# A change to a kernel

A Trainium2 kernel in raw Bass. Each change is traced through the code before it is run; then its result is given, and at the end why.

## The inputs

From the reference program:

~~~python
D_MODEL = 1024
BATCH = 1
SEQ = 256
DEPTH = 2
DEC_BATCH = 8
DEC_SEQ = 8
PAST_LEN = 2048
PAGE_SIZE = 128
RET_HEADS = 8
RET_DK = D_MODEL // 2 // RET_HEADS
RET_DV = 2 * RET_DK
RET_CHUNK = 128
MOBA_HEADS = 8
MOBA_HD = D_MODEL // 2 // MOBA_HEADS
MOBA_BLOCK = 256
MOBA_TOPK = 3
MOBA_QCHUNK = 128
ROPE_THETA = 10000.0
D_INNER = 2 * D_MODEL
SSM_HEAD_DIM = 64
SSM_HEADS = D_INNER // SSM_HEAD_DIM
SSM_GROUPS = 8
D_STATE = 128
CONV_W = 4
CONV_DIM = D_INNER + 2 * SSM_GROUPS * D_STATE
SSD_CHUNK = 128
MOE_GROUPS = 4
MOE_EXPERTS_PER_GROUP = 4
N_EXPERTS = MOE_GROUPS * MOE_EXPERTS_PER_GROUP
MOE_TOPK = 2
EXPERT_FF = D_MODEL // 2
MOE_TOKEN_BLOCK = 1024
NORM_EPS = 1e-6
EVEN_IN = 2 * RET_HEADS * RET_DK + 2 * RET_HEADS * RET_DV + 3 * MOBA_HEADS * MOBA_HD
EVEN_OUT = RET_HEADS * RET_DV + MOBA_HEADS * MOBA_HD
ODD_IN = D_INNER + CONV_DIM + SSM_HEADS
F32 = jnp.float32
kernel_name = "hybrid_retention_moba_ssd_hmoe_step"
~~~

The reference program's inputs, by name, type and shape:

~~~text
x_prompt: float32 [1, 256, 1024]
x_sample: float32 [8, 8, 1024]
state_ret: float32 [1, 8, 8, 64, 128]
cache_k: float32 [1, 160, 128, 8, 64]
cache_v: float32 [1, 160, 128, 8, 64]
page_table: int32 [8, 16]
state_ssm: float32 [1, 8, 32, 64, 128]
state_conv: float32 [1, 8, 3, 4096]
norm_mix: float32 [2, 1024]
norm_ffn: float32 [2, 1024]
w_in_even: float32 [1, 1024, 4608]
w_out_even: float32 [1, 1536, 1024]
q_norm: float32 [1, 64]
k_norm: float32 [1, 64]
w_in_odd: float32 [1, 1024, 6176]
conv_w: float32 [1, 4, 4096]
conv_b: float32 [1, 4096]
dt_bias: float32 [1, 32]
a_log: float32 [1, 32]
d_skip: float32 [1, 32]
ssd_norm: float32 [1, 2048]
w_out_odd: float32 [1, 2048, 1024]
w_router_group: float32 [2, 1024, 4]
w_router_expert: float32 [2, 1024, 16]
w_expert_gate: float32 [2, 16, 1024, 512]
w_expert_up: float32 [2, 16, 1024, 512]
w_expert_down: float32 [2, 16, 512, 1024]
~~~

## The kernel

This version passes the check below. Parts that the changes do not touch are left out, as marked.

~~~python
from contextlib import ExitStack
import numpy as np
import concourse.bass as bass
from concourse import mybir
F32 = mybir.dt.float32
I32 = mybir.dt.int32
ALU = mybir.AluOpType
ACT = mybir.ActivationFunctionType
AX_X = mybir.AxisListType.X
P = 128
D_MODEL, SEQ, DEC_BATCH, DEC_SEQ, PAST_LEN, PAGE = 1024, 256, 8, 8, 2048, 128
KC = D_MODEL // P
# ... lines 13 to 29 left out
CAP = 96
ST = CAP // 32
# ... lines 32 to 35 left out
def shape_constants():
# ... lines 37 to 65 left out
    before = np.broadcast_to(np.arange(8)[None, :] < np.arange(8)[:, None], (P, 8, 8))
    out = dict(cos=cos, sin=sin, dmat=dmat, kdec=by_tile(kdec), qdec=qdec, stdec=stdec, bmask=bmask, maskp=maskp,
               masks=masks, before=before, causal=ok, earlier=np.triu(np.ones((P, P)), 1),
               number=(CAP * np.arange(N_EXPERTS) + 1)[None, :].repeat(P, 0), ident=np.eye(P), ones=np.ones((P, P)))
    return {k: np.ascontiguousarray(v).astype(f) for k, v in out.items()}
class Own:
    def __init__(self, eng, sem, start=0):
        self.eng, self.sem, self.base, self.n, self.others = eng, sem, start, 0, []
# ... lines 74 to 80 left out
        for sem, value in self.others:
# ... lines 82 to 91 left out
def build(nc, d):
    with ExitStack() as ctx:
# ... lines 94 to 96 left out
        def sem(name):
            if name not in sems:
                sems[name] = ctx.enter_context(nc.semaphore(name))
            return sems[name]
# ... lines 101 to 157 left out
        def load_slot(sp, s, src, cols=None):
            k = src.shape[0] // P
            dst = ring[:, s, 0:k * src.shape[1]].rearrange("p (k n) -> p k n", k=k)
            sp.dma_start(dst, src.rearrange("(k p) n -> p k n", p=P)).then_inc(sem(f"slot{s}_loaded"), 16)
        def slot_loaded(pe, s, use):
            pe.wait_ge(sem(f"slot{s}_loaded"), 16 * use)
        def even_weights(sp):
            for n, c in enumerate(EVEN_COLS):
                if n >= N_SLOTS:
                    sp.wait_ge(sem("proj_done"), 3 * (n - N_SLOTS + 1))
                load_slot(sp, n % N_SLOTS, d["w_in_even"][0][:, c:c + 512])
        def norm_act(act, own, k, ready):
            ready(act)
            own.step_to(act.activation(sq_all, hT[:, :, :].rearrange("p a b -> p (a b)"), ACT.Square), sem("norm_sq"), k + 1)
            act.wait_ge(sem("norm_sum"), k + 1)
            own.step_to(act.activation(rs_all, bank[0][:, 0:NT], ACT.Sqrt, bias=eps[:, :], scale=1.0 / D_MODEL),
                       sem("norm_root"), k + 1)
        def norm_pe(pe, k):
            pe.wait_ge(sem("norm_sq"), k + 1)
            for c in range(KC):
                mm = pe.matmul(bank[0][:, 0:NT], ones[:, :], sq_all[:, NT * c:NT * c + NT], start=(c == 0), stop=(c == KC - 1))
            mm.then_inc(sem("norm_sum"), 1)
        def norm_dve(dve, own, k, gain):
            own(dve.memset(xnT[:, :, NT:NTP], 0.0))
            dve.wait_ge(sem("norm_root"), k + 1)
            own(dve.reciprocal(rs_all, rs_all))
            own.settle()
            for c in range(KC):
                ins = dve.scalar_tensor_tensor(out=xnT[:, c, 0:NT], in0=hT[:, c, :], scalar=gain[:, c:c + 1],
                                               in1=rs_all, op0=ALU.mult, op1=ALU.mult)
                if c < KC - 1:
                    own(ins)
            own.step_to(ins, sem("xn_ready"), k + 1)
        def transpose_x_pe(pe):
            pe.wait_ge(sem("x_loaded"), 48)
            pe.wait_ge(sem("consts_loaded"), 16 * N_CONSTS)
            for c in range(KC):
                for t, n in ((0, P), (1, P), (2, NS)):
                    mm = pe.transpose(bank[c][:, P * t:P * t + n], x_tok[0:n, t, P * c:P * c + P], ident[0:n, 0:n])
                mm.then_inc(sem("x_turned"), 1)
        def transpose_x_dve(dve, own):
            for c in range(KC):
                dve.wait_ge(sem("x_turned"), c + 1)
                own.step_to(dve.tensor_copy(hT[:, c, :], bank[c][:, 0:NT]), sem("h_ready"), c + 1)
            own.settle()
        PROJ_BANKS = 4
        def even_proj_pe(pe):
            pe.wait_ge(sem("xn_ready"), 1)
            idx = 0
            for n in range(7):
                slot_loaded(pe, n % N_SLOTS, n // N_SLOTS + 1)
                for t in range(3):
                    if idx >= PROJ_BANKS:
                        pe.wait_ge(sem("proj_taken"), idx - PROJ_BANKS + 1)
                    b = bank[1 + idx % PROJ_BANKS]
                    for k in range(KC):
                        mm = pe.matmul(b[:, :], xnT[:, k, P * t:P * t + P], slot_k[n % N_SLOTS][:, k, :],
                                       start=(k == 0), stop=(k == KC - 1))
                    mm.then_inc(sem("proj_done"), 1)
                    idx += 1
            for c in range(8):
                n = 7 + c // 4
                slot_loaded(pe, n % N_SLOTS, n // N_SLOTS + 1)
                pe.wait_ge(sem("proj_taken"), idx - PROJ_BANKS + 1)
                b = bank[1 + idx % PROJ_BANKS]
                for k in range(KC):
                    mm = pe.matmul(b[:, 0:NT], slot_k[n % N_SLOTS][:, k, P * (c % 4):P * (c % 4) + P], xnT[:, k, 0:NT],
                                   start=(k == 0), stop=(k == KC - 1))
                mm.then_inc(sem("proj_done"), 1)
                idx += 1
        def even_proj_act(act, own):
            dests = [(q_tok[x], 0) for x in ("rq", "rk", "mq", "mk", "mv", "rv")] + [(q_tok["rv"], 512)]
            roots = {2: 0, 3: 1}
            idx = 0
            for n, (dst, c0) in enumerate(dests):
                for t in range(3):
                    act.wait_ge(sem("proj_done"), idx + 1)
                    own.step_to(act.copy(dst[:, t, c0:c0 + 512], bank[1 + idx % PROJ_BANKS][:, :]), sem("proj_taken"), idx + 1)
                    idx += 1
            for i in range(2):
# ... lines 238 to 244 stand in the diff
                idx += 1
        def heads(x):
            return x.rearrange("p t (h e) -> p t h e", h=HEADS)
        def even_rope_dve(dve, own):
            H2 = HD // 2
            over = lambda table: table.unsqueeze(2).to_broadcast([P, 3, HEADS, table.shape[2]])
            def rope(x, k):
                xh, a, b = heads(x), heads(rope_a), heads(rope_b)
                own.settle()
                own(dve.tensor_tensor(a, xh, over(cos[:, :, :]), ALU.mult))
                own(dve.tensor_tensor(b[:, :, :, 0:H2], xh[:, :, :, H2:HD], over(sin[:, :, 0:H2]), ALU.mult))
                own(dve.tensor_tensor(b[:, :, :, H2:HD], xh[:, :, :, 0:H2], over(sin[:, :, H2:HD]), ALU.mult))
                own.settle()
                own.step_to(dve.tensor_tensor(x, rope_a, rope_b, ALU.add), sem("roped"), k)
            def head_sums(x, i):
                own.settle()
                own(dve.tensor_tensor(rope_a, x, x, ALU.mult))
                own.settle()
                own.step_to(dve.tensor_reduce(small[:, 24 * i:24 * i + 24].rearrange("p (t h) -> p t h", t=3),
                                             heads(rope_a), AX_X, ALU.add), sem("qk_sums"), i + 1)
                own.settle()
            def qk_norm(x, i, gain):
                dve.wait_ge(sem("qk_roots"), i + 1)
                r = small[:, 24 * i:24 * i + 24]
                own(dve.reciprocal(r, r))
                own.settle()
                own(dve.tensor_tensor(heads(x), heads(x), r.rearrange("p (t h) -> p t h", t=3).unsqueeze(3)
                                      .to_broadcast([P, 3, HEADS, HD]), ALU.mult))
                own.settle()
                own(dve.tensor_tensor(heads(x), heads(x), gain[:, :].unsqueeze(1).unsqueeze(1)
                                      .to_broadcast([P, 3, HEADS, HD]), ALU.mult))
            dve.wait_ge(sem("proj_taken"), 3)
            rope(q_tok["rq"], 1)
            dve.wait_ge(sem("proj_taken"), 6)
            rope(q_tok["rk"], 2)
            dve.wait_ge(sem("proj_taken"), 9)
            head_sums(q_tok["mq"], 0)
            dve.wait_ge(sem("proj_taken"), 12)
            head_sums(q_tok["mk"], 1)
            qk_norm(q_tok["mq"], 0, qg)
            rope(q_tok["mq"], 3)
            qk_norm(q_tok["mk"], 1, kg)
            rope(q_tok["mk"], 4)
            own.step_to(dve.tensor_tensor(q_dec[0:NS, :].rearrange("p (h e) -> p h e", h=HEADS),
                                         heads(q_tok["rq"])[0:NS, 2, :, :],
                                         qdec[:, :].unsqueeze(2).to_broadcast([NS, HEADS, HD]), ALU.mult), sem("roped"), 5)
            own.settle()
        TURNS = [("rq", j) for j in range(4)] + [("rk", j) for j in range(4)] + [("mq", j) for j in range(4)] \
            + [("dec", 0)] + [("mk", j) for j in range(4)]
        TURN_OF = {"rq": (1, rqT), "rk": (2, rkT), "mq": (3, mqT), "mk": (4, mkT)}
        def even_turn_pe(pe):
            for r, (x, j) in enumerate(TURNS):
                if r >= 2:
                    pe.wait_ge(sem("turn_taken"), r - 1)
                b = bank[5 + r % 2]
                if x == "dec":
                    pe.wait_ge(sem("roped"), 5)
                    for jj in range(4):
                        mm = pe.transpose(b[:, NS * jj:NS * jj + NS], q_dec[0:NS, P * jj:P * jj + P], ident[0:NS, 0:NS])
                else:
                    pe.wait_ge(sem("roped"), 5)
                    for t, n in ((0, P), (1, P), (2, NS)):
                        mm = pe.transpose(b[:, P * t:P * t + n], q_tok[x][0:n, t, P * j:P * j + P], ident[0:n, 0:n])
                mm.then_inc(sem("turned"), 1)
        def even_turn_act(act, own):
            act.wait_ge(sem("proj_done"), 29)
            for r, (x, j) in enumerate(TURNS):
                act.wait_ge(sem("turned"), r + 1)
                b = bank[5 + r % 2]
                if x == "dec":
                    ins = act.copy(qdT, b[:, 0:4 * NS].rearrange("p (j t) -> p j t", j=4))
                else:
                    if x == "mk" and j == 0:
                        act.wait_ge(sem("turned"), 13)
                    ins = act.copy(TURN_OF[x][1][:, j, :], b[:, 0:NT])
                own.step_to(ins, sem("turn_taken"), r + 1)
        def rows(h):
            return slice(HD * (h % 2), HD * (h % 2) + HD)
        def retention_pe(pe):
            rv, rk = q_tok["rv"], q_tok["rk"]
# ... lines 325 to 580 left out
        before = part(2432, 8, 8, of=xn_flat)
# ... lines 582 to 901 left out
        x_in = part(5120, KC, CAP, of=arena), part(5888, KC, CAP, of=arena)
# ... lines 903 to 949 left out
        def gate_rows_act(act, l):
            act.wait_ge(sem("gate_turned"), l + 1)
            act.copy(gate_T[0:16, :], bank[0][0:16, 0:NT]).then_inc(sem("gates_moved"), 1)
            act.wait_ge(sem("gates_moved"), 33 * l + 1)
            act.dma_start(gate_dram[l], gate_T[0:16, :]).then_inc(sem("gates_moved"), 16)
            act.wait_ge(sem("gates_moved"), 33 * l + 17)
            act.dma_start(gates, gate_dram[l].rearrange("e n -> (e n)").rearrange("(a m) -> a m", a=1)
                          .to_broadcast([P, N_EXPERTS * NT]).rearrange("p (e n) -> p e n", e=N_EXPERTS))\
                .then_inc(sem("gates_moved"), 16)
# ... lines 959 to 1070 left out
        def experts_act(act, l):
            def turn(e, par, half, first=False, last=False):
                if not last:
                    for f in range(FC):
                        act.wait_ge(sem("gu_ready"), 4 * e + f + 1 + UP * l)
                        wait_pos(act, "hid_done", 4 * e + f - 1 + UP * l)
                        act.activation(sil[:, f % 2, :], bank[1 + f % 2][:, 0:NT], ACT.Silu).then_inc(sem("sil_done"), 1)
            over_experts(act, None, turn, 0)
# ... lines 1079 to 1102 left out
        def few_pe(pe, l):
            E = N_EXPERTS * l
            def turn_x(e, par):
                pe.wait_ge(sem(f"x{par}_rows"), 128 * l + 16 * (e // 2 + 1))
                for half in range(2):
# ... lines 1108 to 1111 left out
                    for c in range(4):
                        mm = pe.transpose(bank[half][:, CAP * c:CAP * c + CAP], x_rows[0:CAP, par, P * (4 * half + c):P * (4 * half + c) + P],
                                          ident[0:CAP, 0:CAP])
# ... lines 1115 to 1165 left out
        def few_act(act, l):
            E = N_EXPERTS * l
            def load_x(e):
# ... lines 1169 to 1171 left out
                act.dma_start(x_rows[0:CAP, par, :], x_dram[CAP * e:CAP * e + CAP, :]).then_inc(sem(f"x{par}_rows"), 16)
            def take_x(e):
                act.wait_ge(sem("xs_turned"), 2 * (E + e) + 1)
                act.copy(x_in[e % 2][:, 0:4, :], bank[0][:, 0:4 * CAP].rearrange("p (k n) -> p k n", k=4)).then_inc(sem("x_in_a"), 1)
# ... lines 1176 to 1178 left out
            def take_y(e, s):
                n = ST * (E + e) + s
                act.wait_ge(sem("down_done"), DN * l + 8 * e + (3, 6, 8)[s])
                if s < 2:
                    wait_pos(act, f"y{e % 2}_stored", 64 * (8 * l + e // 2))
                act.copy(y_rows[:, e % 2, s, :], bank[6][:, 0:256]).then_inc(sem("y_taken_a"), 1)
            def store_y(e):
                n = ST * (E + e + 1)
                act.wait_ge(sem("y_taken_a"), (n + 1) // 2)
                act.wait_ge(sem("y_taken_d"), n // 2)
                for c in range(4):
                    act.dma_start(y_dram[CAP * e:CAP * e + CAP, 256 * c:256 * c + 256].rearrange("(s r) n -> r s n", s=ST),
                                  y_rows[pair_rows(c), e % 2, :, :]).then_inc(sem(f"y{e % 2}_stored"), 16)
            act.wait_ge(sem("rows_moved"), 192 * l + 96)
            load_x(0)
            load_x(1)
            take_x(0)
            load_x(2)
            for e in range(N_EXPERTS):
                for s in range(ST):
                    silu(e, s)
                if e + 1 < N_EXPERTS:
                    take_x(e + 1)
                if e + 3 < N_EXPERTS:
                    load_x(e + 3)
                for s in range(ST):
                    if (ST * (E + e) + s) % 2 == 0:
                        take_y(e, s)
                store_y(e)
            act.sem_inc(sem("gates_moved"), 33)
            act.sem_inc(sem("sil_done"), UP - ST * N_EXPERTS)
        def few_dve(dve, own, l):
            E = N_EXPERTS * l
            hi, lo = r1[7:9]
            g_hi, g_lo = r1[0:2]
            def step(ins):
                own(ins)
                own.settle()
            def take_x(e):
                dve.wait_ge(sem("xs_turned"), 2 * (E + e) + 2)
                dve.tensor_copy(x_in[e % 2][:, 4:8, :], bank[1][:, 0:4 * CAP].rearrange("p (k n) -> p k n", k=4)).then_inc(sem("gu_done"), 1)
            def hidden(e, s):
                dve.wait_ge(sem("sil_done"), UP * l + ST * e + s + 1)
                dve.tensor_tensor(hid_s[:, s, :], sil_s[:, s, :], bank[2 + s][:, P:2 * P], ALU.mult).then_inc(sem("hid_done"), 1)
            def take_hidden(e):
                dve.wait_ge(sem("hid_turned"), HT * l + e + 1)
                dve.tensor_copy(hid_t, bank[5][:, 0:ST * P].rearrange("p (s n) -> p s n", s=ST)).then_inc(sem("hid_t_set"), 1)
            def take_y(e, s):
                dve.wait_ge(sem("down_done"), DN * l + 8 * e + (3, 6, 8)[s])
                if s < 2:
                    wait_pos(dve, f"y{e % 2}_stored", 64 * (8 * l + e // 2))
                dve.tensor_copy(y_rows[:, e % 2, s, :], bank[7][:, 0:256]).then_inc(sem("y_taken_d"), 1)
            for at, g in ((hi, g_hi), (lo, g_lo)):
                step(dve.tensor_tensor(r16, place, at.to_broadcast([P, 3, 16]), ALU.is_equal))
                step(dve.tensor_tensor(r16, r16, gate_tok, ALU.mult))
                step(dve.tensor_reduce(g, r16, AX_X, ALU.add))
            take_x(0)
            for e in range(N_EXPERTS):
                for s in range(ST):
                    hidden(e, s)
                if e + 1 < N_EXPERTS:
                    take_x(e + 1)
                take_hidden(e)
                for s in range(ST):
                    if (ST * (E + e) + s) % 2 == 1:
                        take_y(e, s)
            dve.sem_inc(sem("acc_done"), DN - KC)
            dve.wait_ge(sem("rows_moved"), 192 * l + 192)
            for t, n in TILES:
                step(dve.tensor_scalar(y_pick[0:n, 0, t, :], y_pick[0:n, 0, t, :], g_hi[0:n, t, :], None, ALU.mult))
                own.step_to(dve.scalar_tensor_tensor(out=y_pick[0:n, 0, t, :], in0=y_pick[0:n, 1, t, :], scalar=g_lo[0:n, t, :],
                                                     in1=y_pick[0:n, 0, t, :], op0=ALU.mult, op1=ALU.add), sem("gu_done"), UP * l + N_EXPERTS + t + 1)
            for c in range(KC):
                dve.wait_ge(sem("hid_turned"), HT * l + N_EXPERTS + c + 1)
                dve.tensor_tensor(hT[:, c, :], hT[:, c, :], bank[c % 4][:, 0:NT], ALU.add).then_inc(sem("acc_done"), 1)
            dve.wait_ge(sem("acc_done"), DN * l + DN)
            own.settle()
            dve.sem_inc(sem("gu_done"), UP - N_EXPERTS - 3)
            dve.sem_inc(sem("hid_done"), UP - ST * N_EXPERTS)
        def moe_pool(pool, l):
# ... lines 1259 to 1265 stand in the diff
                        .then_inc(sem("rows_moved"), 16)
            for par in range(2):
                pool.wait_ge(sem(f"y{par}_stored"), 512 * (l + 1))
            for c in range(2):
                for t, n in TILES:
                    pool.indirect_dma_start(y_pick[0:n, c, t, :], None, y_dram, bass.IndirectOffsetOnAxis(slot_i[0:n, c, t:t + 1], 0))\
                        .then_inc(sem("rows_moved"), 16)
        def moe_pe(pe, l):
# ... lines 1274 to 1280 stand in the diff
                experts_pe(pe, l)
                pe.sem_inc(sem("xs_turned"), 2 * N_EXPERTS)
                pe.sem_inc(sem("hid_turned"), HT)
        def moe_act(act, own, l):
# ... lines 1285 to 1312 stand in the diff
            w = d[["w_expert_gate", "w_expert_up", "w_expert_down"][q]][l][bass.ds(e, 1)].rearrange("a k n -> (a k) n")
            load_slot(sp, 3 * par + q, w)
        def experts_sp(sp, l):
            with sp.Fori(1, N_EXPERTS // 2) as i:
                for par in range(2):
                    e = 2 * i + par
                    sp.wait_ge(sem("gu_ready"), 4 * e - 4 + UP * l)
                    expert_piece(sp, l, e, par, 0)
                    expert_piece(sp, l, e, par, 1)
                    sp.wait_ge(sem("down_done"), 8 * e - 8 + DN * l)
                    expert_piece(sp, l, e, par, 2)
        y_tok = part(0, 3, D_MODEL)
        def finish_pe(pe, ready):
            ready(pe)
            for t, n in ((0, P), (1, P), (2, NS)):
                for half in range(2):
                    b = bank[2 * t + half]
                    for c in range(4):
                        mm = pe.transpose(b[0:n, P * c:P * c + P], hT[:, 4 * half + c, P * t:P * t + n], ident[:, :])
                    mm.then_inc(sem("y_turned"), 1)
        def finish_act(act, own):
            for t, n in ((0, P), (1, P), (2, NS)):
                for half in range(2):
                    act.wait_ge(sem("y_turned"), 2 * t + half + 1)
                    own(act.copy(y_tok[0:n, t, 512 * half:512 * half + 512], bank[2 * t + half][0:n, :]))
                own.settle()
                dst = d["y_prompt"][0][P * t:P * t + P, :] if t < 2 else d["y_sample"].rearrange("b t n -> (b t) n")
                act.dma_start(dst, y_tok[0:n, t, :]).then_inc(sem("y_stored"), 16)
            act.wait_ge(sem("y_stored"), 48)
        half1, half3 = ring[:, 1, SLOT // 2:], ring[:, 3, SLOT // 2:]
        slots45 = ring[:, 4:6, :].rearrange("p a b -> p (a b)")
        RAW = 3 + SEQ + DEC_BATCH * (3 + DEC_SEQ)
        raw = part(0, 4, RAW)
        conv = part(1400, 2, NT)
        xc = part(2040, 2, 4, NT)
        xdt, xtl = part(4600, 3, 256), part(5368, 3, 256)
        b_tok = part(6136, 3, D_STATE)
        cb = part(7544, TRI)
        cs_rows = part(7992, 2, 4, NT)
        wts = part(10552, 4, TRI)
        y_sb, y_sq, y_rs = part(12344, 2, NT), part(12984, 2, NT), part(13624, NT)
        tails = part(14000, 32, 27)
        p_st = part(14864, 2, 256)
        cin_tok = part(9800, 4096)
        dt_v, dt_e, dt_w, dt_l, dt_m, dt, cs, tail, dtl = (part(10552 + 330 * i, NT) for i in range(9))
        b_diag = part(0, 8, D_STATE, of=half1)
        cin = half1[:, 1024:1792].rearrange("p (c r) -> p c r", c=32)
        stT = half3[:, 0:2048].rearrange("p (c b n) -> p c b n", c=2, b=8)
        causal = part(15504, TRI)
        y_cat = part(0, 16, NT, of=slots45)
        stb = [[part(5120, 8, D_STATE, of=slots45), part(6144, 8, D_STATE, of=slots45)],
               [part(7168, 8, D_STATE, of=slots45), part(0, 8, D_STATE, of=cat_flat)]]
        z_s = part(1024, 2, 2, NT, of=cat_flat)
        e_rows = part(2304, 16, NS, of=cat_flat)
        e_last = part(3328, 16, 8, of=cat_flat)
        tok3 = part(3456, 3, 96, of=cat_flat)
        y_in = part(3744, NS, of=cat_flat)
        w_dt = small[:, :].rearrange("p (k n) -> p k n", k=KC)
        cos_flat, sin_flat = (x[:, :, :].rearrange("p a b -> p (a b)") for x in (cos, sin))
        cw = part(0, 32, CONV_W, of=cos_flat)
        cbias = part(128, 32, of=cos_flat)
        skip, gain = part(0, 16, of=sin_flat), part(16, 16, of=sin_flat)
        dtb, alog, aexp = (sin_flat[0:32, 32 + i:33 + i] for i in range(3))
        H = slice(0, SSM_HEADS)
        def odd_setup_pool(pool):
            pool.wait_ge(sem("sm_ready"), 1)
            for dst, src in ((w_dt, d["w_in_odd"][0][:, 6144:6176].rearrange("(k p) n -> p k n", p=P)), (cw, d["conv_w"]),
                             (cbias, d["conv_b"]), (gain, d["ssd_norm"]), (dtb, d["dt_bias"]), (alog, d["a_log"])):
                pool.dma_start(dst, src).then_inc(sem("odd_consts"), 16)
            for g in range(2):
                pool.dma_start(skip[HD * g:HD * g + HD], d["d_skip"][g:g + 1].to_broadcast([HD, 16])).then_inc(sem("odd_consts"), 16)
            pool.wait_ge(sem("acc_done"), DN)
            pool.dma_start(cin_tok[0:24], d["state_conv"][0].rearrange("b r c -> (b r) c")).then_inc(sem("cin_loaded"), 16)
            pool.wait_ge(sem("xn_ready"), 3)
            pool.dma_start(causal, d["c_causal"]).then_inc(sem("odd_consts"), 16)
        ODD_CONSTS = 16 * 8
        def odd_weights(sp, g, par):
            for s, cols in ((2 * par, ((0, 256, 256), (2048, 256, 256))), (2 * par + 1, ((4096, 128, 128), (5120, 128, 128)))):
                width = cols[0][2] * 2
                dst = ring[:, s, 0:KC * width].rearrange("p (k n) -> p k n", k=KC)
# ... lines 1393 to 1794 left out
                dve.wait_ge(sem("yi_done"), s + 1)
                b, y = bank[6 + c], y_sb[:, c, :]
                own(dve.tensor_tensor(y_in, b[:, NT:NT + NS], e_rows[:, bass.ds(2 * s + c, 1), :].rearrange("p a n -> p (a n)"), ALU.mult))
                own.step_to(dve.scalar_tensor_tensor(out=y, in0=xc[:, par, c, :], scalar=skip[:, bass.ds(2 * s + c, 1)],
                                                    in1=b[:, 0:NT], op0=ALU.mult, op1=ALU.add), sem("y_taken"), 2 * s + c + 1)
                own.settle()
                own(dve.tensor_tensor(y[:, SEQ:NT], y[:, SEQ:NT], y_in, ALU.add))
                own.settle()
                own.step_to(dve.tensor_tensor(y, y, z_s[:, par, c, :], ALU.mult), sem("yz_set"), 2 * s + c + 1)
                own.settle()
            def normalise(s):
                dve.wait_ge(sem("y_root"), s + 1)
                own(dve.reciprocal(y_rs, y_rs))
                own.settle()
                for c in range(2):
                    ins = dve.scalar_tensor_tensor(out=y_cat[:, bass.ds(2 * s + c, 1), :].rearrange("p a n -> p (a n)"),
                                                   in0=y_sb[:, c, :], scalar=gain[:, bass.ds(2 * s + c, 1)], in1=y_rs,
                                                   op0=ALU.mult, op1=ALU.mult)
                    if c == 0:
                        own(ins)
                ins.then_inc(sem("y_normed"), 1)
            def turn(g, par, first=False, last=False):
                s, sp_ = g - 1, 1 - par
                if not first:
                    segments(s, sp_)
                    for t, n in ((0, P), (1, P), (2, NS)):
                        x_to_tok(s, t, n)
                    weights(s)
                    update(s, sp_, 0)
                if not last:
                    convolve(g, 0)
                    convolve(g, 1)
                if not first:
                    y_out(s, sp_, 0)
                    y_out(s, sp_, 1)
                    update(s, sp_, 1)
                if not last:
                    convolve(g, 2)
                    convolve(g, 3)
                if not first:
                    normalise(s)
            over_samples(dve, own, turn, 2 * 67)
        tails_tok = part(0, 4096)
        def odd_out_pe(pe):
            pe.wait_ge(sem("y_normed"), GROUPS)
            pe.wait_ge(sem("conv_done"), 4 * GROUPS)
            for i in range(8):
                if i >= 4:
                    pe.wait_ge(sem("tails_taken"), i - 3)
                for c in range(4):
                    mm = pe.transpose(bank[4 + i % 4][0:27, P * c:P * c + P], tails[:, 4 * i + c, :], ident[:, :])
                mm.then_inc(sem("tails_turned"), 1)
            for s in range(4):
                slot_loaded(pe, s, 18 if s == 3 else 19)
            for c in range(KC):
                if c >= 4:
                    pe.wait_ge(sem("h_ready"), 2 * KC + c - 3)
                for k in range(16):
                    mm = pe.matmul(bank[c % 4][:, 0:NT], slot_f[k // 4][:, k % 4, P * c:P * c + P], y_cat[:, k, :],
                                   start=(k == 0), stop=(k == 15))
                mm.then_inc(sem("odd_out"), 1)
        def odd_out_act(act, own):
            for i in range(8):
                act.wait_ge(sem("tails_turned"), i + 1)
                own.step_to(act.copy(tails_tok[0:27, 512 * i:512 * i + 512], bank[4 + i % 4][0:27, :]), sem("tails_taken"), i + 1)
            own.settle()
            act.dma_start(d["conv_prompt"][0, 0], tails_tok[0:3]).then_inc(sem("tails_stored"), 16)
            act.dma_start(d["conv_sample"][0].rearrange("b r c -> (b r) c"), tails_tok[3:27]).then_inc(sem("tails_stored"), 16)
        def odd_out_dve(dve, own):
            for c in range(KC):
                dve.wait_ge(sem("odd_out"), c + 1)
                own.step_to(dve.tensor_tensor(hT[:, c, :], hT[:, c, :], bank[c % 4][:, 0:NT], ALU.add), sem("h_ready"), 2 * KC + c + 1)
            own.settle()
        @block.sync
        def _(sp):
            sp.dma_start(x_tok[:, 0:2, :], d["x_prompt"][0].rearrange("(t p) n -> p t n", p=P)).then_inc(sem("x_loaded"), 32)
            sp.dma_start(x_tok[0:NS, 2, :], d["x_sample"].rearrange("b t n -> (b t) n")).then_inc(sem("x_loaded"), 16)
            sp.wait_ge(sem("consts_loaded"), 16 * N_CONSTS)
            even_weights(sp)
            sp.wait_ge(sem("eps_set"), 2)
# ... lines 1875 to 1881 stand in the diff
            expert_piece(sp, 0, 0, 0, 1)
            sp.wait_ge(sem("kt_turned"), 128)
            expert_piece(sp, 0, 1, 1, 0)
            expert_piece(sp, 0, 1, 1, 1)
            sp.wait_ge(sem("p_turned"), 40)
            expert_piece(sp, 0, 0, 0, 2)
            sp.wait_ge(sem("v_used"), 32)
            expert_piece(sp, 0, 0, 0, 0)
            expert_piece(sp, 0, 1, 1, 2)
            experts_sp(sp, 0)
            odd_sp(sp)
            odd_out_sp(sp)
            sp.wait_ge(sem("odd_out"), KC)
            for e in range(2):
                for q in range(3):
                    expert_piece(sp, 1, e, e, q)
            experts_sp(sp, 1)
            for s in ("s00", "s01", "s10", "s11", "ps0", "ps1"):
                sp.wait_ge(sem(s + "_stored"), 64)
            sp.wait_ge(sem("tails_stored"), 32)
        @block.tensor
        def _(pe):
            transpose_x_pe(pe)
            norm_pe(pe, 0)
            even_proj_pe(pe)
            even_turn_pe(pe)
            retention_pe(pe)
            prompt_attn_pe(pe)
            sample_attn_pe(pe)
            even_out_pe(pe)
            norm_pe(pe, 1)
            moe_pe(pe, 0)
            norm_pe(pe, 2)
            odd_setup_pe(pe)
            odd_turn_pe(pe)
            odd_groups_pe(pe)
            odd_out_pe(pe)
            norm_pe(pe, 3)
            moe_pe(pe, 1)
            finish_pe(pe, lambda e: e.wait_ge(sem("acc_done"), 2 * DN))
        @block.scalar
        def _(act):
            own = Own(act, sem("act_steps"))
            load_consts(act)
            act.wait_ge(sem("eps_set"), 1)
            norm_act(act, own, 0, lambda e: e.wait_ge(sem("h_ready"), KC))
            even_proj_act(act, own)
            even_turn_act(act, own)
            retention_act(act, own)
            prompt_attn_act(act, own)
            sample_attn_act(act, own)
            norm_act(act, own, 1, lambda e: e.wait_ge(sem("h_ready"), 2 * KC))
            moe_act(act, own, 0)
            norm_act(act, own, 2, lambda e: e.wait_ge(sem("acc_done"), 8 * N_EXPERTS))
            odd_setup_act(act, own)
            odd_groups_act(act, own)
            odd_out_act(act, own)
            norm_act(act, own, 3, lambda e: e.wait_ge(sem("h_ready"), 3 * KC))
            act.wait_ge(sem("tails_stored"), 32)
            moe_act(act, own, 1)
            finish_act(act, own)
        @block.vector
        def _(dve):
            own = Own(dve, sem("dve_steps"))
            dve.memset(eps[:, :], EPS).then_inc(sem("eps_set"), 1)
            dve.memset(cat_flat[:, 0:D_MODEL], 0.0).then_inc(sem("eps_set"), 1)
            transpose_x_dve(dve, own)
            dve.wait_ge(sem("consts_loaded"), 16 * N_CONSTS)
            norm_dve(dve, own, 0, g_mix[:, 0, :])
            even_rope_dve(dve, own)
            retention_dve(dve, own)
            prompt_attn_dve(dve, own)
            sample_setup_dve(dve, own)
            sample_attn_dve(dve, own)
            even_out_dve(dve, own)
            norm_dve(dve, own, 1, g_ffn[:, 0, :])
            moe_dve(dve, own, 0)
            norm_dve(dve, own, 2, g_mix[:, 1, :])
            odd_setup_dve(dve, own)
            odd_groups_dve(dve, own)
# ... lines 1962 to 2009 left out
~~~

## The check

Each version is built for the chip and then run in the instruction-level simulator with its race detector on. The run must end, and the outputs must be finite and agree with the reference within bounds. A version can fail by a data race, a semaphore race, a deadlock, NaN or inf, wrong values, a read of memory that it has not written, or a refusal by the build. The simulator fills memory that was never written with NaN and refuses most reads of bytes that still belong to an earlier tile.

## Change 1, to the kernel above

~~~diff
--- before.py
+++ after.py
@@ -238,7 +238,7 @@
                 act.wait_ge(sem("qk_sums"), i + 1)
                 own.step_to(act.activation(small[:, 24 * i:24 * i + 24], small[:, 24 * i:24 * i + 24], ACT.Sqrt,
                                           bias=eps[:, :], scale=1.0 / HD), sem("qk_roots"), i + 1)
-            act.wait_ge(sem("x_loaded"), 48 + 16 * 16)
+            act.wait_ge(sem("x_loaded"), 48 + 16 * 28)
             for c in range(8):
                 act.wait_ge(sem("proj_done"), idx + 1)
                 own.step_to(act.activation(catT[:, c, :], bank[1 + idx % PROJ_BANKS][:, 0:NT], ACT.Silu), sem("proj_taken"), idx + 1)
@@ -1259,7 +1259,7 @@
             pool.wait_ge(sem("route_step"), 5 * l + 5)
             pool.wait_ge(sem("moved_taken"), MOVES * (l + 1))
             if l == 0:
-                pool.wait_ge(sem("x_loaded"), 48 + 16 * 16)
+                pool.wait_ge(sem("x_loaded"), 48 + 16 * 28)
             for c in range(2):
                 for t, n in TILES:
                     pool.indirect_dma_start(x_dram, bass.IndirectOffsetOnAxis(slot_i[0:n, c, t:t + 1], 0), xn_tok[0:n, t, :], None)\
@@ -1274,7 +1274,7 @@
             route_pe(pe, l)
             pe.wait_ge(sem("route_step"), 5 * l + 4)
             n = pe.value_load(route_i[0:1, 0:1], min_val=0, max_val=NT)
-            with pe.If(n <= CAP):
+            with pe.If(n <= 7):
                 few_pe(pe, l)
             with pe.Else():
                 gate_rows_pe(pe, l)
@@ -1285,28 +1285,28 @@
             route_act(act, own, l)
             act.wait_ge(sem("route_step"), 5 * l + 4)
             n = act.value_load(route_i[0:1, 0:1], min_val=0, max_val=NT)
-            with act.If(n <= CAP):
+            with act.If(n <= 7):
                 few_act(act, l)
             with act.Else():
                 act.wait_ge(sem("rows_moved"), 192 * l + 96)
-                gate_rows_act(act, l)
-                experts_act(act, l)
                 for par in range(2):
                     act.sem_inc(sem(f"x{par}_rows"), 128)
                     act.sem_inc(sem(f"y{par}_stored"), 512)
                 act.sem_inc(sem("x_in_a"), N_EXPERTS)
                 act.sem_inc(sem("y_taken_a"), ST * N_EXPERTS // 2)
+                gate_rows_act(act, l)
+                experts_act(act, l)
         def moe_dve(dve, own, l):
             route_dve(dve, own, l)
             n = dve.value_load(route_i[0:1, 0:1], min_val=0, max_val=NT)
-            with dve.If(n <= CAP):
+            with dve.If(n <= 7):
                 before = own.n
                 few_dve(dve, own, l)
                 few_steps = own.n - before
             with dve.Else():
+                dve.wait_ge(sem("rows_moved"), 192 * l + 192)
                 experts_dve(dve, l)
                 dve.sem_inc(sem("dve_steps"), few_steps)
-                dve.wait_ge(sem("rows_moved"), 192 * l + 192)
                 dve.sem_inc(sem("hid_t_set"), N_EXPERTS)
                 dve.sem_inc(sem("y_taken_d"), ST * N_EXPERTS // 2)
         def expert_piece(sp, l, e, par, q):
@@ -1875,7 +1875,7 @@
             sp.wait_ge(sem("x_loaded"), 48)
             for n in range(14):
                 sp.dma_start(x_dram[P * n:P * n + P, :], cat_flat[:, 0:D_MODEL]).then_inc(sem("x_loaded"), 16)
-            for n in range(12, 14):
+            for n in range(14):
                 sp.dma_start(y_dram[P * n:P * n + P, :], cat_flat[:, 0:D_MODEL]).then_inc(sem("x_loaded"), 16)
             keys_sp(sp)
             sp.wait_ge(sem("s_done"), 32)
~~~

### Trace

1. The hunks, in diff order.
   - `even_proj_act`: the wait on `x_loaded` rises from 304 to 496, ahead of the `catT` writes.
   - `moe_pool`: the same rise for l = 0, ahead of the scatter into `x_dram`.
   - `moe_pe`: the branch test becomes `n <= 7`.
   - `moe_act`: same test; the `sem_inc` lines on `x{par}_rows`, `y{par}_stored`, `x_in_a`, `y_taken_a` now precede `gate_rows_act` and `experts_act`.
   - `moe_dve`: same test; the wait for `rows_moved` 192l+192 now precedes `experts_dve`.
   - `block.sync`: the `y_dram` zeroing covers blocks 0..13 instead of 12..13.

2. Does the count on `x_loaded` match? The x loads give 32 + 16 = 48. The two loops now issue 14 + 14 = 28 DMAs, each +16, so the total is 48 + 448 = 496. Before, 14 + 2 = 16 gave 304. Both waits ask for the complete total, so a partial count from several DMAs in flight cannot satisfy them.

3. Do those stores read a source that is overwritten early? They read `cat_flat[:, 0:D_MODEL]`, memset before `eps_set` reaches 2, which sync awaits. The next printed writer, the Silu into `catT`, sits behind 496. Sync issues all 28 without a wait between them, so the higher wait cannot block its own producers.

4. Which branch runs? 320 tokens with two choices each make 640 assignments over 16 experts, a mean of 40. If `route_i[0:1, 0:1]` holds the largest load, as the old test against CAP implies, it is at least 40, so all three engines take Else in both layers. Its computing line is left out. All three load the same cell, so they agree.

5. What does the gather read in Else? No `store_y` runs. Pool still does `indirect_dma_start(y_pick..., y_dram, ...)`. Slots lie below 1536 for loads within CAP; blocks 0..13 cover rows 0..1791. Those zeros are finished, since pool waited for 496 before its l = 0 scatter. With only blocks 12 and 13 zeroed this would be an unwritten read; the last hunk closes it.

6. Can the moved waits deadlock at l = 0? Pool scatters six times, `rows_moved` 96. Act waits 96, adds 512 to each `y{par}_stored`; pool passes 512 and gathers six times, reaching 192. Vector waits 192, then runs the experts. Pool needs `route_step` 5 and `moved_taken`, due from routing, before the branch. At l = 1 the values are 288, 1024, 384. No cycle shows.

7. Can one wait be met by the wrong increments? Act's 96 can only be met by the scatter, because the gather needs act's later `sem_inc`. Vector's 192 needs all twelve DMAs. At l = 1 the second `y{par}_stored` increment follows 288, which pool reaches only past its first wait. The early `x_in_a` and `y_taken_a` increments serve waits printed only in the few path. `gates_moved` runs 1, 17, 33, each awaited; the other branch adds 33.

8. Do the remaining totals hold? Vector still adds `few_steps`, `hid_t_set`, `y_taken_d`; tensor adds `xs_turned` and `hid_turned`. The `gu_done` and `hid_done` padding in the few path lifts them to UP, so the expert path is the one that defines UP.

9. Is memory now shared between the gather and the experts? The gather writes `y_pick`, 2×3×1024 words per partition. Vector is held until it has landed, closing any overlap with `hid` or accumulation that vector writes. Act is not held: right after the increments it writes `gate_T`, then DMAs `gates`, then Silu into `sil`. If `y_pick` aliased these, nothing would order them; the Trainium skill says only a completion semaphore orders DMAs. The layouts of `y_pick`, `gates` and `sil` are left out, so this stays possible but unshown. The old order instead let the gather run beside vector's last expert work.

10. Do later users of `y_pick` need it? Only the few path reads it, and in Else vector awaited its completion before going on, so reuse by the next layer follows that wait.

11. Weighing: branch choice, zeroed rows, semaphore totals and deadlock all close. The riskiest access is the gather into `y_pick` beside act's writes of `gates` and `sil`; for vector it is closed by `dve.wait_ge(sem("rows_moved"), 192 * l + 192)`, for act no printed line decides. A pass is forecast, with a data race as the main alternative.

Verdict before the run: it passes the check (chance of passing: 60 in 100).

### Result

The version passed the check.

## Why change 1 passed

A near version produced NaN or inf:

~~~text
NonfiniteError: y_slots has 131072 nan elements, 100% of the runs that the gather moves
~~~

From that version to this one:

~~~diff
--- before.py
+++ after.py
@@ -239,5 +239,5 @@
                 own.step_to(act.activation(small[:, 24 * i:24 * i + 24], small[:, 24 * i:24 * i + 24], ACT.Sqrt,
                                           bias=eps[:, :], scale=1.0 / HD), sem("qk_roots"), i + 1)
-            act.wait_ge(sem("x_loaded"), 48 + 16 * 16)
+            act.wait_ge(sem("x_loaded"), 48 + 16 * 28)
             for c in range(8):
                 act.wait_ge(sem("proj_done"), idx + 1)
@@ -1260,5 +1260,5 @@
             pool.wait_ge(sem("moved_taken"), MOVES * (l + 1))
             if l == 0:
-                pool.wait_ge(sem("x_loaded"), 48 + 16 * 16)
+                pool.wait_ge(sem("x_loaded"), 48 + 16 * 28)
             for c in range(2):
                 for t, n in TILES:
@@ -1290,6 +1290,4 @@
             with act.Else():
                 act.wait_ge(sem("rows_moved"), 192 * l + 96)
-                gate_rows_act(act, l)
-                experts_act(act, l)
                 for par in range(2):
                     act.sem_inc(sem(f"x{par}_rows"), 128)
@@ -1297,4 +1295,6 @@
                 act.sem_inc(sem("x_in_a"), N_EXPERTS)
                 act.sem_inc(sem("y_taken_a"), ST * N_EXPERTS // 2)
+                gate_rows_act(act, l)
+                experts_act(act, l)
         def moe_dve(dve, own, l):
             route_dve(dve, own, l)
@@ -1305,7 +1305,7 @@
                 few_steps = own.n - before
             with dve.Else():
+                dve.wait_ge(sem("rows_moved"), 192 * l + 192)
                 experts_dve(dve, l)
                 dve.sem_inc(sem("dve_steps"), few_steps)
-                dve.wait_ge(sem("rows_moved"), 192 * l + 192)
                 dve.sem_inc(sem("hid_t_set"), N_EXPERTS)
                 dve.sem_inc(sem("y_taken_d"), ST * N_EXPERTS // 2)
@@ -1876,5 +1876,5 @@
             for n in range(14):
                 sp.dma_start(x_dram[P * n:P * n + P, :], cat_flat[:, 0:D_MODEL]).then_inc(sem("x_loaded"), 16)
-            for n in range(12, 14):
+            for n in range(14):
                 sp.dma_start(y_dram[P * n:P * n + P, :], cat_flat[:, 0:D_MODEL]).then_inc(sem("x_loaded"), 16)
             keys_sp(sp)
~~~

The weakest place is pool's gather from `y_dram` in the Else branch. With `n <= 7` against a mean of 640 / 16 = 40 rows per expert, Else likely runs (the line that sets `route_i` is left out). There `store_y` never executes, yet pool still gathers six times.

What keeps it right is the second `for n in range(14):` in `block.sync`, which zeroes rows 0 to 1791. With `48 + 16 * 28` = 496, the full total on `x_loaded`, pool cannot pass until all 28 stores have landed. The rule is the check's: unwritten memory holds NaN. That full totals are needed comes from the Trainium skill's page on DMA, since an intermediate count does not tell which bytes have landed.

The near version zeroed only `range(12, 14)`, rows 1536 to 1791. Its message gives 131072 = 128 × 1024 NaN elements, 100% of what the gather moves: one full 128-row gather. `y_slots` is likely `y_dram`.

The new loop with the old 304 is not run; it could let pool go before the last stores. The vector wait moved before `experts_dve` keeps vector's expert work from running beside the gather. Whether those buffers overlap is unprinted.

The trace in hindsight. The forecast was right. Step 5 decided it, with step 2's total of 496.
Step 7 goes beyond the printed lines in one place and is false in another. "1, 17, 33, each awaited": the printed waits on `gates_moved` reach `33 * l + 1` and `33 * l + 17`; none for 33 is printed. "serve waits printed only in the few path": that holds for `y_taken_a`, but no wait on `x_in_a` is printed.
Step 3 (that `catT` lies in `cat_flat`), step 4 (what `route_i` holds), step 5 (slots below 1536) and step 10 (no unseen reader of `y_pick`) rested on left-out lines.
Step 9's doubt, the gather beside act's writes of `gates` and `sil`, is settled for the checker: no race was reported. The chip is not run.

To carry over. When a change makes the usual branch one that skips a DRAM buffer's stores while a gather outside the branch still reads it, check that every row the gather can reach is written earlier, and that the wait asks for the full count of those stores.
